# A change to a kernel

A Trainium2 kernel in raw Bass. Each change is traced through the code before it is run; then its result is given, and at the end why.

## The inputs

From the reference program:

~~~python
D_MODEL = 1024
BATCH = 1
SEQ = 512
DEPTH = 2
HEAD_DIM = 64
N_HEADS = D_MODEL // HEAD_DIM
SB_HEADS = N_HEADS // 2
NSA_HEADS = N_HEADS - SB_HEADS
NSA_KV_GROUPS = 2
FOX_HEADS = N_HEADS
CMP_LEN = 32
CMP_STRIDE = 16
SEL_LEN = 64
SEL_TOP = 16
WINDOW = 512
N_BRANCH = 3
Q_BLOCK = 128
ROPE_THETA = 500000.0
ROT_DIM = HEAD_DIM // 4
D_FF = 256 * ((8 * D_MODEL // 3 + 255) // 256)
CONV_WIDTH = 3
NORM_EPS = 1e-6
N_EVEN = (DEPTH + 1) // 2
N_ODD = DEPTH // 2
SB_W = SB_HEADS * HEAD_DIM
NSA_QW = NSA_HEADS * HEAD_DIM
NSA_KVW = NSA_KV_GROUPS * HEAD_DIM
EVEN_SPLITS = (SB_W, SB_W, SB_W, NSA_QW) + (NSA_KVW,) * 6 + (NSA_HEADS * N_BRANCH,)
EVEN_IN = sum(EVEN_SPLITS)
FOX_W = FOX_HEADS * HEAD_DIM
ODD_SPLITS = (FOX_W, FOX_W, FOX_W, FOX_HEADS)
ODD_IN = sum(ODD_SPLITS)
DEPTH_2 = 1
CTX_LEN = 256
GRID_W = 64
NA_HEADS = 8
NA_WIDTH = NA_HEADS * HEAD_DIM
NA_WIN_ROWS = 8
NA_WIN_COLS = 16
GM_GROUPS = 8
GM_CHUNK = 128
GM_WIDTH = D_MODEL // 2
PEER_HEADS = 8
EPS = 1e-6
def setup_inputs(seed=0):
    out = dict(first_inputs(seed))
    for name, value in second_inputs(seed + 1).items():
        if name != "x":
            out[name + "_2"] = value
    return out
def setup_inputs(seed=0):
    import zlib
    import numpy as np
    out = dict(_drawn_inputs(seed))
    spreads = {}
    factors = {'attn_norm': 2.957,
     'ev_cmp_pos_k': 8.0,
     'ffn_conv_b': 3.838,
     'final_norm': 2.691,
     'ctx_2': 6.579,
     'c_ctx_2': 4.355,
     'ada_b_2': 3.747,
     'norm1_g_2': 8.0,
     'norm2_g_2': 192.842,
     'na_rpb_2': 200.0,
     'gm_ln_g_2': 64.0,
     'gm_bs_2': 34.594,
     'w_proj_a_2': 2.861,
     'final_g_2': 178.181}
    for name, (base, spread) in spreads.items():
        noise = np.random.default_rng([zlib.crc32(name.encode()), seed]).standard_normal(out[name].shape)
        drawn = base * np.exp(spread * noise) if base else spread * noise
        out[name] = jnp.asarray(drawn.astype(out[name].dtype))
    for name, factor in factors.items():
        out[name] = (out[name] * factor).astype(out[name].dtype)
    return out
~~~

## The kernel

This version passes the check below. Parts that the changes do not touch are left out, as marked.

~~~python
import itertools
from contextlib import ExitStack
import numpy as np
import concourse.bass as bass
from concourse import mybir
F32 = mybir.dt.float32
F32R = mybir.dt.float32r
U32 = mybir.dt.uint32
ALU = mybir.AluOpType
ACT = mybir.ActivationFunctionType
AX = mybir.AxisListType
P = 128
D = 1024
KT = D // P
T = 512
TT = T // P
DH = 64
FF = 2816
FFT = FF // P
FFH = FFT // 2
# ... lines 21 to 32 left out
NA_BAND = 256
# ... lines 34 to 42 left out
SCALE = 0.125
NEG = -1e30
EPS = 1e-6
COLS = {}
_at = 0
for _name, _n in (("attn_norm", 16), ("ffn_norm", 16), ("final_norm", 8), ("norm1", 8), ("norm2", 8),
                  ("final_g", 8), ("conv_w", 2 * 3 * FFT), ("conv_b", 2 * FFT), ("b_f", 1), ("ada_b", N_ADA),
                  ("ln_g", 4), ("c", 16), ("pe_k", CMP_LEN), ("pe_v", CMP_LEN)):
    COLS[_name] = _at
    _at += _n
N_COLS = _at
# ... lines 54 to 60 stand in the diff
N_TABS = _at
class Signal:
    def __init__(self, nc, stack, name, table, step=1):
        self.name, self.step, self.n = name, step, 0
        self.sem = stack.enter_context(nc.semaphore(name))
        self.known = table.get(name, {})
        self.marks = {}
    def next(self, *event):
        self.n += self.step
        if event:
            self.marks[event] = self.n
        return self.sem, self.step
    def mark(self, *event):
        self.marks[event] = self.n
    def here(self):
        return self.sem, self.n
    def at(self, *event):
        return self.sem, self.known[event] if self.known else 1
# ... lines 79 to 83 left out
    def at(self, u):
        name, n = self.known.get(u, ("act_done", 1))
        return self.signals[name].sem, n
def program(nc, io, table):
    top = ExitStack()
    te, ve, sc, gp, sy = nc.tensor, nc.vector, nc.scalar, nc.gpsimd, nc.sync
# ... lines 90 to 97 left out
    def sb(stack, name, shape, dt=F32):
        return stack.enter_context(nc.sbuf_tensor(name, shape, dt))
    bank = [top.enter_context(nc.psum_tensor(f"bank{b}", [P, 512], F32)) for b in range(8)]
    lin = bank[0:2]
    s_bank, t_bank, o_bank, x_bank = bank[2:4], bank[4:6], bank[6], bank[7]
    o_banks = (o_bank, x_bank)
# ... lines 104 to 111 left out
    ident = sb(top, "ident", [P, P])
# ... lines 113 to 115 left out
    sums = sb(top, "sums", [P, 2 * T])
    acc, nv = sums[:, 0:T], sums[:, T:2 * T]
# ... lines 118 to 122 left out
    def tabs(name, n):
        return io["tabs"][:, TABS[name]:TABS[name] + n]
# ... lines 125 to 150 left out
        U = list(range(a, a + n))
# ... lines 152 to 156 left out
    def split_hi(u):
        if u < n_units:
# ... lines 159 to 162 left out
            sc.activation(w_hi[s][:, 0:n], w_raw[raw_slot[u]][:, 0:n], ACT.Copy).then_inc(*w_hi_made.next(u))
    def split_lo(u):
        if u < n_units:
            s, n = u % 2, width(u)
            ve.wait_ge(*w_hi_made.at(u))
            ve.tensor_tensor(w_lo[s][:, 0:n], w_raw[raw_slot[u]][:, 0:n], w_hi[s][:, 0:n], ALU.subtract).then_inc(*w_lo_made.next(u))
    def split_lo_pool(u):
        if u < n_units:
            s, n = u % 2, width(u)
            gp.wait_ge(*w_hi_made.at(u))
            gp.tensor_tensor(w_lo[s][:, 0:n], w_raw[raw_slot[u]][:, 0:n], w_hi[s][:, 0:n], ALU.subtract).then_inc(*w_lo_made.next(u))
# ... lines 174 to 179 left out
        for low in (False, True):
# ... lines 181 to 194 left out
    def run(steps, n=1 << 30):
        for _ in range(n):
            if next(steps, "ended") == "ended":
                break
# ... lines 199 to 204 left out
    def after(engine, name):
        for s in (pe, dve, act, pool, w_used, w_lo_made):
            sem, n = s.at("end", name)
            if n:
                engine.wait_ge(sem, n)
    def loaded(name):
        return signal(name, 16)
    cols_in, ident_in = loaded("cols_in"), loaded("ident_in")
# ... lines 213 to 253 left out
    def spread_tensor(name, diag, out, n=TT):
# ... lines 255 to 276 left out
    def diagonal(diag, y, n=TT):
# ... lines 278 to 284 left out
    def first_units(name, squares, ua, ub):
        steps = h_unit(ua, lambda k: dve.at("h", name, k))
# ... lines 287 to 289 left out
        steps = h_unit(ub)
# ... lines 291 to 293 left out
    def scaled(dst, lin_part, n=P):
        return ve.tensor_tensor(dst, lin_part, ny[0:n, :], ALU.mult)
# ... lines 296 to 303 left out
                ve.scalar_tensor_tensor(hf[k % 2][:, 0:n], src[:, k, :], gain(k), rows, ALU.mult, ALU.mult).then_inc(*dve.next(name, "scaled", k))
# ... lines 305 to 413 left out
        def gpsimd():
            gp.wait_ge(*act.at("final", "rstd"))
            for k in range(KT):
                gp.wait_ge(*dve.at(name, "scaled", k))
                gp.tensor_scalar(x[:, k, :], x[:, k, :], col("final_norm", k), None, ALU.mult).then_inc(*pool.next())
                gp.wait_ge(*pool.here())
                gp.tensor_tensor(x[:, k, :], x[:, k, :], ny[:, :], ALU.mult).then_inc(*pool.next("final x", k))
# ... lines 421 to 425 left out
    def out_scalar(name, U, then=None, gain=None):
# ... lines 427 to 433 left out
    def out_vector(name, U, then=None, gain=None, by=None):
# ... lines 435 to 444 left out
    def out_proj(name, before, hi, lo, then, gain=None, by=None):
        U = take(KT)
# ... lines 447 to 455 left out
        def gpsimd():
            after(gp, before)
            add_squares_pool(then)
# ... lines 459 to 467 left out
    def turned(v_nat, s, tiles):
        return sc.activation(v_nat, s[:, 0:tiles * P].rearrange("p (j d) -> p j d", j=tiles), ACT.Copy)
    def row_max(S, mx, nm, scale, guard=False):
# ... lines 471 to 473 left out
    def row_scale(Pm, rs, rc, guard=False, gate=None):
# ... lines 475 to 483 left out
    def head_rows(hh):
        return slice(hh * DH, hh * DH + DH)
    def nsa(norm_name, st, o_hi, o_lo):
        names = ("gates", "k_cmp", "v_cmp", "k_sel", "k_win", "v_sel", "v_win")
        U, UQ = dict(zip(names, take(7))), take(4)
# ... lines 489 to 491 left out
        far = sb(st, "nsa_far", [P, P], F32R)
        cfar = sb(st, "cmp_far", [P, TT, 32], F32R)
        ident_r = sb(st, "nsa_ident", [P, P], F32R)
# ... lines 495 to 509 left out
        tab_in, neg_in, cneg_in = loaded("rope_in"), loaded("nsa_neg_in"), loaded("cmp_neg_in")
# ... lines 511 to 518 left out
        Pm = [[[sb(st, f"nsa_p{hh}{m}{b}", [P, w]) for b, w in enumerate(widths)] for m in range(2)] for hh in range(2)]
        ada_w = [sb(st, f"ada_w{b}", [P, KT, 256]) for b in range(2)]
        rows_of = [sb(st, f"ada_rows{b}", [P, 256]) for b in range(2)]
        PT = [[sb(st, f"nsa_pt{hh}{b}", [P, (w + P - 1) // P, P]) for b, w in enumerate(widths)] for hh in range(2)]
# ... lines 523 to 657 left out
        def ada_tensor(g):
            k, half = divmod(g, 2)
            sums = lin[UQ[k // 6] % 2][:, 0:256]
# ... lines 661 to 683 left out
        def ada_vector(p):
            ve.wait_ge(*pe.at("ada turned", 6 * p + 5))
            bias = col("ada_b", 12 * p, 12).unsqueeze(2).to_broadcast([P, 12, 2])
# ... lines 687 to 690 left out
        def place(g):
            m, b = divmod(g, 3)
            p, i = divmod(m, TT)
            return m, b, p, i, (32 if b == 0 else (i + 1) * P)
        def tensor():
            query = None
            for g in range(slots + 3):
# ... lines 698 to 705 left out
                for hh in range(2):
                    rows = head_rows(hh)
                    if g < slots:
                        if m % TT == 0 and b == 0:
                            te.wait_ge(*dve.at("roped", p))
                        if g:
                            te.wait_ge(*act.at("nsa exp", hh, g - 1))
                        key = (kc, keys[0], keys[1])[b]
                        te.matmul(s_bank[hh][:, 0:w], q[p % 2][rows, i * P:(i + 1) * P], key[rows, 0:w], start=True, stop=False)
                for hh in range(2):
                    if g < slots:
                        part, mask = (s_bank[hh][:, 0:32], cfar[:, i, :]) if b == 0 else (s_bank[hh][:, i * P:(i + 1) * P], far[:, :])
                        te.matmul(part, ident_r[:, :], mask, start=False, stop=True).then_inc(*pe.next("nsa scores", hh, g))
                for hh in range(2):
                    if g >= 3:
                        m2, b2, p2, i2, w2 = place(g - 3)
                        te.wait_ge(*dve.at("nsa probs", hh, g - 3))
# ... lines 723 to 725 left out
                        t.then_inc(*pe.next("nsa turned", hh, g - 3))
# ... lines 727 to 735 left out
                if g >= 3:
                    for hh in range(2):
                        te.wait_ge(*act.at("nsa moved", hh, g - 3))
                    if b2 == 0 and i2 == 0 and p2 >= 2:
                        te.wait_ge(*dve.at("nsa out", p2 - 2))
                    for j in range(1 if b2 == 0 else i2 + 1):
                        for hh in range(2):
# ... lines 743 to 746 left out
                            else:
                                t = te.matmul(out, vals[b2 - 1][:, j, rows], PT[hh][b2][:, j, :], start=False, stop=(b2 == 2 and j == i2))
                            if b2 == 0 or j == i2:
                                t.then_inc(*pe.next("nsa sums", hh, g - 3))
        def scalar():
            after(sc, "nsa projections")
            for g in range(slots + 3):
                m, b, p, i, w = place(g)
                if g >= 3:
                    m2, b2, p2, i2, w2 = place(g - 3)
                    for hh in range(2):
                        n = min(P, w2)
                        sc.wait_ge(*pe.at("nsa turned", hh, g - 3))
                        if g >= 6:
                            sc.wait_ge(*pe.at("nsa sums", hh, g - 6))
                        sc.activation(PT[hh][b2][0:n, 0:(w2 + P - 1) // P, :], t_bank[hh][0:n, 0:max(w2, P)].rearrange("p (j q) -> p j q", q=P),
                                      ACT.Copy).then_inc(*act.next("nsa moved", hh, g - 3))
                if g < slots:
                    for hh in range(2):
                        k = 4 * b
                        sc.wait_ge(*dve.at("nsa max", hh, g))
                        if g >= 6:
                            sc.wait_ge(*pe.at("nsa turned", hh, g - 6))
                        sc.activation(Pm[hh][m % 2][b][:, 0:w], s_bank[hh][:, 0:w], ACT.Exp, bias=small[hh][:, k + 1:k + 2], scale=-1.0,
                                      accum_out=small[hh][:, k + 2:k + 3]).then_inc(*act.next("nsa exp", hh, g))
                    if p < 3 and g % 12 == 1:
                        split_hi(UQ[p + 1] + 1)
                if g >= 3 and (g - 3) % 12 == 11:
                    p2 = (g - 3) // 12
                    sc.wait_ge(*pe.at("nsa sums", 1, g - 3))
                    sc.activation(o_hi[:, 4 + p2, :], o_banks[p2 % 2][:, :], ACT.Copy).then_inc(*act.next("nsa out", p2))
        def vector():
            ve.wait_ge(*pool.at("masks"))
            for g in range(slots + 3):
                m, b, p, i, w = place(g)
                if 0 < g <= slots and g % 2 == 0:
                    ada_rows(g // 2 - 1)
                if g < slots:
                    for hh in range(2):
                        S, sm, k = s_bank[hh], small[hh], 4 * b
                        ve.wait_ge(*pe.at("nsa scores", hh, g))
# ... lines 788 to 793 left out
                    for hh in range(2):
                        sm, k = small[hh], 4 * b
                        ve.wait_ge(*act.at("nsa exp", hh, g))
# ... lines 797 to 802 left out
                        Pg = Pm[hh][m % 2][b][:, 0:w]
                        ve.tensor_scalar(Pg, Pg, sm[:, k + 3:k + 4], gates[:, i, c:c + 1], ALU.mult, ALU.mult).then_inc(*dve.next("nsa probs", hh, g))
# ... lines 805 to 815 left out
                if g >= 3 and (g - 3) % 12 == 11:
                    p2 = (g - 3) // 12
                    ve.wait_ge(*act.at("nsa out", p2))
                    ve.tensor_tensor(o_lo[:, 4 + p2, :], o_banks[p2 % 2][:, :], o_hi[:, 4 + p2, :], ALU.subtract).then_inc(*dve.next("nsa out", p2))
# ... lines 820 to 823 left out
        def gpsimd():
            gp.wait_ge(*tab_in.at("in"))
            gp.tensor_tensor(none[:, :], cos[:, 0:256], cos[:, 0:256], ALU.subtract).then_inc(*pool.next("none"))
            gp.memset(kc[:, N_CMP:32], 0.0).then_inc(*pool.next())
            gp.wait_ge(*ident_in.at("in"))
            gp.tensor_copy(ident_r[:, :], ident[:, :]).then_inc(*pool.next())
            gp.wait_ge(*neg_in.at("in"))
            gp.tensor_scalar(far[:, :], q[1][:, 0:P], -1.0, None, ALU.mult).then_inc(*pool.next())
            gp.wait_ge(*cneg_in.at("in"))
            gp.tensor_scalar(cfar[:, :, :], q[1][:, P:2 * P].rearrange("p (t c) -> p t c", t=TT), -1.0, None, ALU.mult).then_inc(*pool.next("masks"))
            after(gp, "nsa projections")
            for k in range(N_ADA // 2):
                if k >= 2:
                    gp.wait_ge(*pe.at("ada", k - 2))
                gp.dma_start(ada_w[k % 2][:, :, :], io["ada_w"][k]).then_inc(*ada_in[k % 2].next(k))
# ... lines 839 to 847 left out
    def pair_scalar(U, buffers, s, name, p):
        v = buffers[2]
# ... lines 850 to 853 left out
        yield
        sc.wait_ge(*pe.at(name, "v turned", p))
        turned(v[s][:, :, :], lin[U[2] % 2], TT).then_inc(*act.next(name, "ready", p))
        bank_of.taken(U[2], act)
    def pair_tensor(U, buffers, name, p):
        vT = buffers[3]
        for n in range(3):
            yield from h_unit(U[n])
# ... lines 862 to 875 stand in the diff
    def stick(before, st, o_hi, o_lo):
        U = [take(3) for _ in range(4)]
        q = [sb(st, f"sb_q{s}", [P, T]) for s in range(2)]
        k = [sb(st, f"sb_k{s}", [P, T]) for s in range(2)]
# ... lines 880 to 1049 stand in the diff
        halves = [(take(2 * FFH), take(KT)) for _ in range(2)]
        g_hi = sb(st, f"g_hi{layer}", [P, FFH, T], F32R)
        g_lo = sb(st, f"g_lo{layer}", [P, FFH, T], F32R)
        a_in = sb(st, f"a_in{layer}", [P, T + 2])
        cv = [sb(st, f"cv{layer}{s}", [P, T]) for s in range(2)]
        gf = sb(st, f"gf{layer}", [P, T])
        bn = sb(st, f"bn{layer}", [P, T])
        g_blocks = [(k, g_hi[:, k, :], g_lo[:, k, :]) for k in range(FFH)]
        def tensor():
# ... lines 1059 to 1066 left out
        def scalar():
            for half, (U, V) in enumerate(halves):
                for f in range(FFH):
# ... lines 1070 to 1077 left out
                    bias = col("conv_b", layer * FFT + half * FFH + f)
                    sc.wait_ge(*dve.at(name, "conv", half, f))
                    sc.activation(cv[1][:, :], cv[0][:, :], ACT.Silu, bias=bias).then_inc(*act.next(name, "silu", half, f))
                    sc.wait_ge(*dve.at(name, "gated", half, f))
                    sc.activation(g_hi[:, f, :], gf[:, :], ACT.Copy).then_inc(*act.next(name, "g hi", half, f))
# ... lines 1083 to 1086 left out
                else:
                    for n, u in enumerate(V):
# ... lines 1089 to 1094 left out
                        sc.activation(hf[1][:, :], x[:, n, :], ACT.Square, scale=col("final_norm", n)).then_inc(*act.next("twin square", n))
        def vector():
            for half, (U, V) in enumerate(halves):
                for f in range(FFH):
# ... lines 1099 to 1109 left out
                    scaled(a_in[:, 2:T + 2], lin[ua % 2][:, :]).then_inc(*dve.next(name, "a", half, f))
# ... lines 1111 to 1120 left out
                    scaled(bn[:, :], lin[ub % 2][:, :]).then_inc(*dve.next(name, "b", half, f))
# ... lines 1122 to 1126 left out
                    ve.tensor_tensor(g_lo[:, f, :], gf[:, :], g_hi[:, f, :], ALU.subtract).then_inc(*dve.next(name, "g", half, f))
# ... lines 1128 to 1131 left out
        def gpsimd():
            after(gp, before)
            gp.wait_ge(*pe.at(norm_name, "sum"))
            if gain is not None:
                add_squares_pool(then)
                return
            gp.memset(acc[:, :], 0.0).then_inc(*pool.next())
            gp.wait_ge(*pool.here())
            gp.memset(nv[:, :], 0.0).then_inc(*pool.next())
            for k in range(KT):
                gp.wait_ge(*act.at("square", then, k))
                gp.wait_ge(*pool.here())
                gp.tensor_tensor(acc[:, :], acc[:, :], hf[0][:, :], ALU.add).then_inc(*pool.next("squares", then, k))
                gp.wait_ge(*act.at("twin square", k))
                gp.tensor_tensor(nv[:, :], nv[:, :], hf[1][:, :], ALU.add).then_inc(*pool.next("twin squares", k))
# ... lines 1147 to 1151 left out
    def fox(norm_name, before, st, o_hi, o_lo):
        uf = take(1)[0]
        U = [take(3) for _ in range(8)]
# ... lines 1155 to 1158 left out
        buffers = (q, k, v, vT)
        neg = sb(st, "fx_neg", [P, P])
        neg_in = loaded("fx_neg_in")
# ... lines 1162 to 1164 left out
        Pm = [[sb(st, f"fx_p{hh}{b}", [P, T]) for b in range(2)] for hh in range(2)]
        PT = [[sb(st, f"fx_pt{hh}{b}", [P, TT, P]) for b in range(2)] for hh in range(2)]
# ... lines 1167 to 1170 left out
        steps = 8 * TT
        def tensor():
# ... lines 1173 to 1176 left out
            turn(vT, lin[U[0][2] % 2], TT).then_inc(*pe.next("fx", "v turned", 0))
            for m in range(steps + 1):
                p, i = divmod(m, TT)
                kw = (i + 1) * P
                if i == 0:
                    more = pair_tensor(U[p + 1], buffers, "fx", p + 1) if p < 7 else iter(())
                for hh in range(2):
                    rows = head_rows(hh)
                    if m < steps:
# ... lines 1186 to 1190 left out
                        if m:
                            te.wait_ge(*act.at("fx exp", hh, m - 1))
# ... lines 1193 to 1195 left out
                        te.matmul(S[:, 0:kw], pick[rows, p, :], cum_lo[rows, 0:kw], start=False, stop=True).then_inc(*pe.next("fx scores", hh, m))
                run(more, 2)
                for hh in range(2):
                    if m:
                        p2, i2 = divmod(m - 1, TT)
# ... lines 1201 to 1219 left out
        def scalar():
# ... lines 1221 to 1237 left out
            for m in range(steps + 1):
                p, i = divmod(m, TT)
                kw = (i + 1) * P
                if i == 0:
                    more = pair_scalar(U[p + 1], buffers, (p + 1) % 2, "fx", p + 1) if p < 7 else iter(())
                if m:
                    p2, i2 = divmod(m - 1, TT)
# ... lines 1245 to 1259 left out
        def vector():
# ... lines 1261 to 1296 left out
            for m in range(steps + 1):
                p, i = divmod(m, TT)
                kw = (i + 1) * P
                if i == 0:
                    more = pair_vector(U[p + 1], buffers, (p + 1) % 2, "fx", p + 1) if p < 7 else iter(())
# ... lines 1302 to 1315 left out
                if m and i == 0:
                    p2 = p - 1
                    ve.wait_ge(*act.at("fx out", p2))
                    ve.tensor_tensor(o_lo[:, p2, :], o_banks[p2 % 2][:, :], o_hi[:, p2, :], ALU.subtract).then_inc(*dve.next("fx out", p2))
        def gpsimd():
            after(gp, before)
            for p in range(8):
                a, b = ident[:, 2 * p:2 * p + 1], ident[:, DH + 2 * p + 1:DH + 2 * p + 2]
                gp.tensor_tensor(pick[:, p, :], a.to_broadcast([P, P]), b.to_broadcast([P, P]), ALU.add).then_inc(*pool.next("fx pick"))
# ... lines 1325 to 1329 left out
    def neighbour(norm_name, before, st, y_hi, y_lo, hc_hi, hc_lo):
        U = [take(3) for _ in range(4)]
# ... lines 1332 to 1336 left out
        bias = [sb(st, f"na_bias{s}", [P, 2, NA_BAND]) for s in range(2)]
        less = [sb(st, f"na_less{s}", [P, 7, NA_BAND]) for s in range(2)]
        mask = sb(st, "na_mask", [P, 3, NA_BAND])
        Pm = [[sb(st, f"na_p{hh}{m}", [P, T]) for m in range(2)] for hh in range(2)]
        PT = [[sb(st, f"na_pt{hh}{m}", [P, TT, P]) for m in range(2)] for hh in range(2)]
# ... lines 1342 to 1345 left out
        steps = 4 * TT
# ... lines 1347 to 1369 left out
        def pair_scalar_ctx(p):
# ... lines 1371 to 1374 left out
            for n, dst in enumerate((q[s][:, :], k[s][:, local], vT[:, local])):
# ... lines 1376 to 1381 left out
                sc.activation(dst.rearrange("p (c r) -> p c r", c=DH), by_column(lin[u % 2][:, :]), ACT.Copy,
                              scale=1.0 if n else -SCALE).then_inc(*act.next("na", "qkv"[n], p))
# ... lines 1384 to 1399 left out
        def tensor():
            run(pair_tensor_ctx(0))
            for m in range(steps + 1):
                p, i = divmod(m, TT)
                if i == 0:
                    more = pair_tensor_ctx(p + 1) if p < 3 else iter(())
# ... lines 1406 to 1416 left out
                if m:
                    p2, i2 = divmod(m - 1, TT)
                    old = (m - 1) % 2
# ... lines 1420 to 1434 left out
        def scalar():
# ... lines 1436 to 1439 left out
            for m in range(steps + 1):
                p, i = divmod(m, TT)
                if i == 0:
                    more = pair_scalar_ctx(p + 1) if p < 3 else iter(())
                run(more, 1)
                if m:
                    old = (m - 1) % 2
# ... lines 1447 to 1458 left out
                if m and i == 0:
                    p2 = p - 1
# ... lines 1461 to 1492 left out
        def gpsimd():
            after(gp, before)
            for edge in (slice(0, NA_EDGE), slice(NA_EDGE + T, NA_CTX)):
                for t in (k[0], k[1], vT):
                    gp.memset(t[:, edge], 0.0).then_inc(*pool.next("na edges"))
            for s in range(2):
                gp.memset(less[s][:, 6, :], 0.0).then_inc(*pool.next())
            gp.wait_ge(*mask_in.at("in"))
            for p in range(4):
                gp.wait_ge(*bias_in[p % 2].at(p))
                if p >= 2:
                    gp.wait_ge(*dve.at("na least", 1, 4 * (p - 1) - 1))
                for edge in range(3):
                    gp.tensor_tensor(less[p % 2][:, 2 * edge:2 * edge + 2, :], mask[:, edge, :].unsqueeze(1).to_broadcast([P, 2, NA_BAND]), bias[p % 2][:, :, :],
                                     ALU.subtract).then_inc(*pool.next("na less", p))
# ... lines 1508 to 1513 left out
        V, U = take(CT), take(CT)
# ... lines 1515 to 1626 left out
        U = [take(3) for _ in range(KT)]
# ... lines 1628 to 1706 left out
        U = take(16)
# ... lines 1708 to 1752 left out
        def gpsimd():
            after(gp, before)
            gp.wait_ge(*w_lo_made.at(U[0]))
            for u in U:
                split_lo_pool(u + 1)
# ... lines 1758 to 1763 left out
        U = take(32)
# ... lines 1765 to 1772 left out
        less = sb(st, "less_last", [P, H8, K16])
# ... lines 1774 to 1895 left out
        def gpsimd():
            after(gp, before)
            gp.wait_ge(*slot16_in.at("in"))
            for i in range(TT):
                if i == 2:
                    first_rows()
                for n in range(8):
                    split_lo_pool(U[8 * i + n] + 1)
                    if n >= 6:
                        heads = slice(0, 4) if n == 6 else slice(4, H8)
                        o = oh[1][:, heads, :, :]
                        gp.wait_ge(*dve.at("places", 1, i))
                        gp.tensor_tensor(o, o, idxf[:, heads, 1, :].unsqueeze(2).to_broadcast([P, 4, K16, K16]), ALU.mult).then_inc(*pool.next("picked", i))
# ... lines 1909 to 1913 left out
    def scatter(before, st, stage, gT, iT, jT, less_g, less_i):
        U = take(16)
        iota = sb(st, "iota", [P, P])
        HOLD = 5
        A = [sb(st, f"oneA{b}", [P, 4, P]) for b in range(HOLD)]
# ... lines 1919 to 1938 left out
        def scalar():
# ... lines 1940 to 1943 left out
            def last_one(s):
                if s < groups:
# ... lines 1946 to 1952 left out
                    sc.activation(A[s % HOLD][:, 3, :], away[s % 2][:, :], ACT.Relu, scale=less_g[:, t:t + 1],
                                  bias=gT[:, t:t + 1]).then_inc(*act.next("last one A", s))
# ... lines 1955 to 1988 left out
        def gpsimd():
            after(gp, before)
            gp.wait_ge(*iota_in.at("in"))
            for s in range(1, groups, 2):
                if s >= HOLD:
                    gp.wait_ge(*pe.at("G", s - HOLD))
                for n in range(4):
                    t = 4 * s + n
                    gp.tensor_scalar(B[s % HOLD][:, n, :], iota[:, :], jT[:, t:t + 1], None, ALU.is_equal).then_inc(*pool.next("one B", s))
# ... lines 1998 to 2029 left out
        e_parts = [[sb(st, f"e_{n}{b}", [P, KT, TD], F32R) for n in ("hi", "lo")] for b in range(2)]
# ... lines 2031 to 2235 left out
        def gpsimd():
            rows = itertools.islice(own_rows(), RING, None)
            for n, kind, slot in rows:
                fetch_row(ring, own_e, n, kind, slot)
            after(gp, before)
            gp.wait_ge(*pe.at("own y"))
            add_squares_pool("peer")
# ... lines 2243 to 2262 left out
    with ExitStack() as st:
        o_hi = sb(st, "o_hi", [P, KT, T], F32R)
        o_lo = sb(st, "o_lo", [P, KT, T], F32R)
        with ExitStack() as s2:
            nsa("attn0", s2, o_hi, o_lo)
        with ExitStack() as s2:
            stick("nsa", s2, o_hi, o_lo)
        out_proj("ev_out", "stick", o_hi, o_lo, "ffn_norm0", ffn_gain[0])
    with ExitStack() as st:
        ffn(0, "ffn_norm0", "ev_out", st, "attn1", attn_gain[1])
    with ExitStack() as st:
        o_hi = sb(st, "fo_hi", [P, KT, T], F32R)
        o_lo = sb(st, "fo_lo", [P, KT, T], F32R)
        with ExitStack() as s2:
            fox("attn1", "ffn0", s2, o_hi, o_lo)
        out_proj("od_out", "fox", o_hi, o_lo, "ffn_norm1", ffn_gain[1])
    with ExitStack() as st:
        cx = sb(st, "ctx_x", [P, KT, CTX])
        cx_in = loaded("ctx_in")
# ... lines 2282 to 2334 left out
def tables():
    t = np.zeros((P, N_TABS), np.float32)
    def put(name, a):
        t[:a.shape[0], TABS[name]:TABS[name] + a.shape[1]] = a
    inv = np.float32(500000.0) ** (-(np.arange(8, dtype=np.float32) * np.float32(2.0) / np.float32(16)))
    for c, s, pos in (("cos", "sin", np.arange(T)), ("cos_cmp", "sin_cmp", np.arange(N_CMP) * 16 + CMP_LEN - 1)):
        ang = (pos.astype(np.float32)[None, :] * inv[:, None]).astype(np.float32).astype(np.float64)
# ... lines 2342 to 2345 left out
                sin[base + half:base + half + 8] = np.sin(ang)
        put(c, cos.astype(np.float32))
        put(s, sin.astype(np.float32))
    perm = np.zeros((P, P), np.float32)
    for base in (0, DH):
        for d in range(8):
            perm[base + 8 + d, base + d] = -1.0
            perm[base + d, base + 8 + d] = 1.0
    put("perm", perm)
# ... lines 2355 to 2362 stand in the diff
        c, other = (first + own_col)[:, None], (first - 8 + off)[None, :]
        start = np.clip(c - 8, 0, DH - 16)
        far = np.where((other >= start) & (other < start + 16), 0.0, -NEG).astype(np.float32)
        masks.append(np.repeat(np.repeat(far, 8, axis=0), 8, axis=1))
    put("na_mask", np.concatenate(masks, 1))
    tok = np.arange(T).reshape(TT, P)
    end = np.arange(32) * 16 + CMP_LEN - 1
    cm = np.where(end[None, None, :] <= tok[:, :, None], 0.0, NEG).astype(np.float32)
    put("cmp_neg", cm.transpose(1, 0, 2).reshape(P, TT * 32))
    put("iota", np.broadcast_to(np.arange(P, dtype=np.float32), (P, P)))
    first = [at + (a - lo) * n for at, lo, hi, n in CAND for a in range(lo, hi)]
    put("slot16", np.broadcast_to(np.array(first + list(range(16)), np.float32), (P, 32)))
    return t
def layout(a):
# ... lines 2377 to 2387 left out
    rows = [wo[0:512]] + [wo[512 + h * DH:512 + (h + 1) * DH] for p in range(4) for h in (p, p + 4)]
# ... lines 2389 to 2409 left out
    U = a["peer_u_2"][0].reshape(PEER_GROUPS, 8, P, KT, P).transpose(0, 1, 4, 3, 2).reshape(PEER_GROUPS, 8, P, D)
# ... lines 2411 to 2414 left out
    rows = {"u_rows": a["peer_u_2"][0].reshape(-1, D), "v_rows": a["peer_v_2"][0].reshape(-1, D)}
    ada = a["ada_w_2"][0].reshape(KT, P, -1, 256).transpose(2, 1, 0, 3)
    out = {**rows, "ada_w": ada, "w8": np.concatenate(u8), "w11": np.concatenate(u11), "tabs": tables()}
# ... lines 2418 to 2420 left out
    cols = np.zeros((P, N_COLS), np.float32)
    def put(name, m):
        cols[:, COLS[name]:COLS[name] + m.shape[1]] = m
    for name, key in (("attn_norm", "attn_norm"), ("ffn_norm", "ffn_norm"), ("final_norm", "final_norm"), ("norm1", "norm1_g_2"),
                      ("norm2", "norm2_g_2"), ("final_g", "final_g_2"), ("conv_w", "ffn_conv_w"), ("conv_b", "ffn_conv_b"),
                      ("ada_b", "ada_b_2"), ("ln_g", "gm_ln_g_2")):
        put(name, by_tile(np.ascontiguousarray(a[key]).reshape(-1)))
    bf = np.zeros((P, 1), np.float32)
    bf[0:16, 0] = bf[DH:DH + 16, 0] = a["od_b_f"][0]
    put("b_f", bf)
    put("c", np.stack([by_tile(a["c_2"].reshape(-1)), by_tile(a["c_ctx_2"])], 2).reshape(P, 16))
    for name, key in (("pe_k", "ev_cmp_pos_k"), ("pe_v", "ev_cmp_pos_v")):
        put(name, np.concatenate([a[key][0].T, a[key][0].T]))
    out["cols"] = cols
    cw = np.zeros((2, P, CMP_LEN, DH), np.float32)
# ... lines 2436 to 2445 left out
    out["bias"] = b.reshape(4, 2, P, NA_BAND).transpose(0, 2, 1, 3)
# ... lines 2447 to 2466 left out
~~~

## The check

Each version is built for the chip and then run in the instruction-level simulator with its race detector on. The run must end, and the outputs must be finite and agree with the reference within bounds. A version can fail by a data race, a semaphore race, a deadlock, NaN or inf, wrong values, a read of memory that it has not written, or a refusal by the build. The simulator fills memory that was never written with NaN and refuses most reads of bytes that still belong to an earlier tile.

## Change 1, to the kernel above

~~~diff
--- before.py
+++ after.py
@@ -54,7 +54,7 @@
 TABS = {}
 _at = 0
 for _name, _n in (("cos", T), ("sin", T), ("cos_cmp", 32), ("sin_cmp", 32), ("perm", P), ("ident", P),
-                  ("causal_neg", P), ("strict_t", P), ("tri", P), ("na_mask", 3 * NA_BAND), ("cmp_neg", TT * 32),
+                  ("causal_neg", P), ("before_neg", P), ("na_mask", 3 * NA_BAND), ("cmp_neg", TT * 32),
                   ("iota", P), ("slot16", 32)):
     TABS[_name] = _at
     _at += _n
@@ -862,14 +862,15 @@
         te.wait_ge(*dve.at(name, "v", p))
         turn(vT, lin[U[2] % 2], TT).then_inc(*pe.next(name, "v turned", p))
         yield
-    def pair_vector(U, buffers, s, name, p):
+    def pair_vector(U, buffers, s, name, p, flip=False):
         q, k, v, vT = buffers
         for n, dst in enumerate((q[s], k[s], vT)):
             yield
             split_lo(U[n] + 1)
             yield
             ve.wait_ge(*w_used.at(U[n]))
-            scaled(dst[:, :], lin[U[n] % 2][:, :]).then_inc(*dve.next(name, "qkv"[n], p))
+            to = dst[:, ::-1] if flip and n else dst[:, :]
+            scaled(to, lin[U[n] % 2][:, :]).then_inc(*dve.next(name, "qkv"[n], p))
             if n < 2:
                 bank_of.taken(U[n], dve)
         yield
@@ -880,170 +881,126 @@
         v = [sb(st, f"sb_v{s}", [P, TT, P]) for s in range(2)]
         vT = sb(st, "sb_vT", [P, T])
         buffers = (q, k, v, vT)
-        strict = sb(st, "strict", [P, P])
-        tri = sb(st, "tri", [P, P])
-        strict_in, tri_in = loaded("strict_in"), loaded("tri_in")
-        ident_r, far, later, rest = (sb(st, f"sb_{n}", [P, P], F32R) for n in ("ident", "far", "later", "rest"))
-        tt = [sb(st, f"sb_t{hh}", [P, T]) for hh in range(2)]
-        ls = [[sb(st, f"sb_ls{hh}{m}", [P, T]) for m in range(2)] for hh in range(2)]
-        lk = [sb(st, f"sb_lk{hh}", [P, T]) for hh in range(2)]
-        lk_hi = [[sb(st, f"sb_lk_hi{hh}{m}", [P, T], F32R) for m in range(2)] for hh in range(2)]
-        lk_lo = [[sb(st, f"sb_lk_lo{hh}{m}", [P, T], F32R) for m in range(2)] for hh in range(2)]
+        neg = sb(st, "sb_neg", [P, P])
+        neg_in = loaded("sb_neg_in")
+        soft = [sb(st, f"sb_soft{hh}", [P, T]) for hh in range(2)]
+        low = [sb(st, f"sb_low{hh}", [P, T]) for hh in range(2)]
+        Pm = [[sb(st, f"sb_p{hh}{b}", [P, T]) for b in range(2)] for hh in range(2)]
+        PT = [[sb(st, f"sb_pt{hh}{b}", [P, TT, P]) for b in range(2)] for hh in range(2)]
         steps = 4 * TT
-        def place(m):
-            p, n = divmod(m, TT)
-            lo = T - (n + 1) * P
-            return p, n, slice(lo, T), slice(lo + P, T), slice(lo, lo + P)
         def tensor():
             after(te, before)
             run(pair_tensor(U[0], buffers, "sb", 0))
             for m in range(steps + 1):
-                p, n, w, behind, diag = place(m)
-                old = (m - 1) % 2
-                if n == 0:
+                p, i = divmod(m, TT)
+                kw = (i + 1) * P
+                if i == 0:
                     more = pair_tensor(U[p + 1], buffers, "sb", p + 1) if p < 3 else iter(())
                 for hh in range(2):
                     rows = head_rows(hh)
                     if m < steps:
-                        if n == 0:
+                        if i == 0:
                             te.wait_ge(*act.at("sb", "ready", p))
                             te.wait_ge(*dve.at("sb", "k", p))
                         if m:
-                            te.wait_ge(*dve.at("sb keep", hh, m - 1))
-                        te.matmul(s_bank[hh][:, w], k[p % 2][rows, diag], q[p % 2][rows, w], start=True, stop=False)
-                for hh in range(2):
-                    if m < steps:
-                        if m == 0:
-                            te.wait_ge(*pool.at("sb tables"))
-                        te.matmul(s_bank[hh][:, diag], ident_r[:, :], far[:, :], start=False, stop=True).then_inc(*pe.next("sb scores", hh, m))
-                for hh in range(2):
-                    if m:
-                        p2, n2, w2, behind2, diag2 = place(m - 1)
-                        hi, lo = lk_hi[hh], lk_lo[hh]
-                        if m >= 2:
-                            te.wait_ge(*dve.at("sb sum", hh, m - 2))
-                        if n2:
-                            te.matmul(t_bank[hh][:, behind2], rest[:, :], hi[m % 2][:, behind2], start=False, stop=False, skip_group_check=True)
-                            te.matmul(t_bank[hh][:, behind2], rest[:, :], lo[m % 2][:, behind2], start=False, stop=False, skip_group_check=True)
-                for hh in range(2):
-                    if m:
-                        hi, lo = lk_hi[hh], lk_lo[hh]
-                        te.wait_ge(*act.at("sb hi", hh, m - 1))
-                        if n2:
-                            te.matmul(t_bank[hh][:, diag2], later[:, :], hi[old][:, diag2], start=False, stop=False, skip_group_check=True)
-                            te.matmul(t_bank[hh][:, behind2], later[:, :], hi[old][:, behind2], start=False, stop=False, skip_group_check=True)
-                        else:
-                            te.matmul(t_bank[hh][:, w2], later[:, :], hi[old][:, w2], start=True, stop=False)
-                        te.wait_ge(*pool.at("sb lo", hh, m - 1))
-                        te.matmul(t_bank[hh][:, w2], later[:, :], lo[old][:, w2], start=False, stop=True, skip_group_check=(n2 > 0)).then_inc(*pe.next("sb after", hh, m - 1))
-                run(more, 4)
+                            te.wait_ge(*dve.at("sb power", hh, m - 1))
+                        te.matmul(s_bank[hh][:, 0:kw], q[p % 2][rows, i * P:(i + 1) * P], k[p % 2][rows, T - kw:T], start=True, stop=True).then_inc(*pe.next("sb scores", hh, m))
                 run(more, 2)
                 if m:
-                    for hh in range(2):
-                        rows = head_rows(hh)
-                        j = TT - 1 - n2
-                        te.wait_ge(*act.at("sb power", hh, m - 1))
-                        if n2 == 0 and p2:
-                            te.wait_ge(*dve.at("sb out", p2 - 1))
-                        t = te.matmul(o_bank[rows, diag2], v[p2 % 2][:, j, rows], ls[hh][old][:, diag2], start=(n2 == 0), stop=False)
-                        if n2:
-                            t = te.matmul(o_bank[rows, behind2], v[p2 % 2][:, j, rows], ls[hh][old][:, behind2], start=False, stop=(j == 0))
-                        t.then_inc(*pe.next("sb sums", hh, m - 1))
-                run(more, 2 if n < TT - 1 else 1 << 30)
+                    p2, i2 = divmod(m - 1, TT)
+                    for hh in range(2):
+                        te.wait_ge(*act.at("sb probs", hh, m - 1))
+                        for j in range(i2 + 1):
+                            t = te.transpose(t_bank[hh][:, j * P:(j + 1) * P], Pm[hh][(m - 1) % 2][:, j * P:(j + 1) * P], ident[:, :])
+                        t.then_inc(*pe.next("sb turned", hh, m - 1))
+                run(more, 2)
+                if m:
+                    for hh in range(2):
+                        te.wait_ge(*act.at("sb moved", hh, m - 1))
+                    if i2 == 0 and p2 >= 2:
+                        te.wait_ge(*dve.at("sb out", p2 - 2))
+                    for j in range(i2 + 1):
+                        for hh in range(2):
+                            rows = head_rows(hh)
+                            t = te.matmul(o_banks[p2 % 2][rows, i2 * P:(i2 + 1) * P], v[p2 % 2][:, TT - 1 - i2 + j, rows], PT[hh][(m - 1) % 2][:, j, :],
+                                          start=(j == 0), stop=(j == i2))
+                            if j == i2:
+                                t.then_inc(*pe.next("sb sums", hh, m - 1))
+                run(more, 3 if i < TT - 1 else 1 << 30)
         def scalar():
             after(sc, before)
-            sc.dma_start(strict[:, :], tabs("strict_t", P)).then_inc(*strict_in.next("in"))
-            sc.dma_start(tri[:, :], tabs("tri", P)).then_inc(*tri_in.next("in"))
+            sc.dma_start(neg[:, :], tabs("before_neg", P)).then_inc(*neg_in.next("in"))
             sc.preload_act_table_set("natural_log_exp_and_others")
             run(pair_scalar(U[0], buffers, 0, "sb", 0))
             for m in range(steps + 1):
-                p, n, w, behind, diag = place(m)
-                if n == 0:
+                p, i = divmod(m, TT)
+                kw = (i + 1) * P
+                if i == 0:
                     more = pair_scalar(U[p + 1], buffers, (p + 1) % 2, "sb", p + 1) if p < 3 else iter(())
                 if m < steps:
                     for hh in range(2):
-                        t = tt[hh]
-                        sc.wait_ge(*pe.at("sb scores", hh, m))
+                        t = soft[hh][:, 0:kw]
+                        sc.wait_ge(*dve.at("sb masked", hh, m))
                         if m:
-                            sc.wait_ge(*dve.at("sb less", hh, m - 1))
-                        sc.activation(t[:, w], s_bank[hh][:, w], ACT.Abs, scale=SCALE).then_inc(*act.next("sb abs", hh, m))
+                            sc.wait_ge(*dve.at("sb left", hh, m - 1))
+                        sc.activation(t, s_bank[hh][:, 0:kw], ACT.Abs, scale=SCALE).then_inc(*act.next("sb abs", hh, m))
                         sc.wait_ge(*act.here())
-                        sc.activation(t[:, w], t[:, w], ACT.Exp, scale=-1.0).then_inc(*act.next("sb exp", hh, m))
+                        sc.activation(t, t, ACT.Exp, scale=-1.0).then_inc(*act.next("sb exp", hh, m))
+                    for hh in range(2):
+                        t = soft[hh][:, 0:kw]
+                        sc.wait_ge(*act.at("sb exp", hh, m))
+                        sc.activation(t, t, ACT.Ln, bias=1.0).then_inc(*act.next("sb log", hh, m))
                 run(more, 1)
-                for hh in range(2):
-                    if m < steps:
-                        sc.wait_ge(*act.at("sb exp", hh, m))
-                        sc.activation(tt[hh][:, w], tt[hh][:, w], ACT.Ln, bias=1.0).then_inc(*act.next("sb log", hh, m))
-                    if m:
-                        w2 = place(m - 1)[2]
-                        l2 = ls[hh][(m - 1) % 2]
-                        sc.wait_ge(*dve.at("sb sum", hh, m - 1))
-                        sc.activation(l2[:, w2], l2[:, w2], ACT.Exp).then_inc(*act.next("sb power", hh, m - 1))
-                for hh in range(2):
-                    if m < steps:
-                        sc.wait_ge(*dve.at("sb keep", hh, m))
-                        if m >= 2:
-                            sc.wait_ge(*pe.at("sb after", hh, m - 1))
-                        sc.activation(lk_hi[hh][m % 2][:, w], lk[hh][:, w], ACT.Copy).then_inc(*act.next("sb hi", hh, m))
-                run(more, 1 if n < TT - 1 else 1 << 30)
-                if m and n == 0:
-                    p2 = p - 1
+                if m:
+                    p2, i2 = divmod(m - 1, TT)
+                    for hh in range(2):
+                        sc.wait_ge(*pe.at("sb turned", hh, m - 1))
+                        sc.activation(PT[hh][(m - 1) % 2][:, 0:i2 + 1, :], t_bank[hh][:, 0:(i2 + 1) * P].rearrange("p (j q) -> p j q", q=P),
+                                      ACT.Copy).then_inc(*act.next("sb moved", hh, m - 1))
+                if m < steps:
+                    for hh in range(2):
+                        pm = Pm[hh][m % 2][:, 0:kw]
+                        sc.wait_ge(*dve.at("sb power", hh, m))
+                        sc.activation(pm, pm, ACT.Exp).then_inc(*act.next("sb probs", hh, m))
+                run(more, 1 if i < TT - 1 else 1 << 30)
+                if m and i == 0:
                     sc.wait_ge(*pe.at("sb sums", 1, m - 1))
-                    sc.activation(o_hi[:, p2, :], o_bank[:, :], ACT.Copy).then_inc(*act.next("sb out", p2))
+                    sc.activation(o_hi[:, p2, :], o_banks[p2 % 2][:, :], ACT.Copy).then_inc(*act.next("sb out", p2))
         def vector():
             after(ve, before)
-            run(pair_vector(U[0], buffers, 0, "sb", 0))
+            run(pair_vector(U[0], buffers, 0, "sb", 0, flip=True))
+            ve.wait_ge(*neg_in.at("in"))
             for m in range(steps + 1):
-                p, n, w, behind, diag = place(m)
-                if n == 0:
-                    more = pair_vector(U[p + 1], buffers, (p + 1) % 2, "sb", p + 1) if p < 3 else iter(())
-                for hh in range(2):
-                    if m:
-                        w2 = place(m - 1)[2]
-                        l2 = ls[hh][(m - 1) % 2]
-                        ve.wait_ge(*pe.at("sb after", hh, m - 1))
-                        ve.tensor_tensor(l2[:, w2], t_bank[hh][:, w2], l2[:, w2], ALU.add).then_inc(*dve.next("sb sum", hh, m - 1))
-                for hh in range(2):
-                    if m < steps:
-                        ve.wait_ge(*act.at("sb abs", hh, m))
-                        if m >= 2:
-                            ve.wait_ge(*pe.at("sb sums", hh, m - 2))
-                        ve.tensor_scalar(ls[hh][m % 2][:, w], s_bank[hh][:, w], SCALE, 0.0, ALU.mult, ALU.min).then_inc(*dve.next("sb min", hh, m))
+                p, i = divmod(m, TT)
+                kw = (i + 1) * P
+                if i == 0:
+                    more = pair_vector(U[p + 1], buffers, (p + 1) % 2, "sb", p + 1, flip=True) if p < 3 else iter(())
+                if m < steps:
+                    for hh in range(2):
+                        ve.wait_ge(*pe.at("sb scores", hh, m))
+                        ve.tensor_tensor(s_bank[hh][:, 0:P], s_bank[hh][:, 0:P], neg[:, :], ALU.add).then_inc(*dve.next("sb masked", hh, m))
+                    for hh in range(2):
+                        ve.wait_ge(*dve.at("sb masked", hh, m))
+                        ve.tensor_scalar(low[hh][:, 0:kw], s_bank[hh][:, 0:kw], -SCALE, 0.0, ALU.mult, ALU.min).then_inc(*dve.next("sb low", hh, m))
                 run(more, 1)
                 if m < steps:
                     for hh in range(2):
-                        l, kk = ls[hh][m % 2], lk[hh]
+                        pm = Pm[hh][m % 2][:, 0:kw]
                         ve.wait_ge(*act.at("sb log", hh, m))
-                        ve.wait_ge(*dve.at("sb min", hh, m))
-                        ve.tensor_tensor(l[:, w], l[:, w], tt[hh][:, w], ALU.subtract).then_inc(*dve.next("sb less", hh, m))
+                        ve.wait_ge(*dve.at("sb low", hh, m))
+                        if m >= 2:
+                            ve.wait_ge(*pe.at("sb turned", hh, m - 2))
+                        ve.tensor_tensor_scan(pm, low[hh][:, 0:kw], soft[hh][:, 0:kw], 0.0, ALU.add, ALU.subtract).then_inc(*dve.next("sb left", hh, m))
                         ve.wait_ge(*dve.here())
-                        if m:
-                            ve.wait_ge(*act.at("sb hi", hh, m - 1))
-                            ve.wait_ge(*pool.at("sb lo", hh, m - 1))
-                        ve.scalar_tensor_tensor(kk[:, w], s_bank[hh][:, w], -SCALE, l[:, w], ALU.mult, ALU.add).then_inc(*dve.next("sb keep", hh, m))
-                run(more, (1, 1, 2, 1 << 30)[n])
-                if m and n == 0:
+                        ve.scalar_tensor_tensor(pm, s_bank[hh][:, 0:kw], SCALE, pm, ALU.mult, ALU.add).then_inc(*dve.next("sb power", hh, m))
+                run(more, (1, 1, 2, 1 << 30)[i])
+                if m and i == 0:
                     p2 = p - 1
                     ve.wait_ge(*act.at("sb out", p2))
-                    ve.tensor_tensor(o_lo[:, p2, :], o_bank[:, :], o_hi[:, p2, :], ALU.subtract).then_inc(*dve.next("sb out", p2))
-        def gpsimd():
-            after(gp, before)
-            gp.wait_ge(*ident_in.at("in"))
-            gp.tensor_copy(ident_r[:, :], ident[:, :]).then_inc(*pool.next())
-            gp.wait_ge(*strict_in.at("in"))
-            gp.tensor_scalar(far[:, :], strict[:, :], -1.0, -NEG, ALU.add, ALU.mult).then_inc(*pool.next())
-            gp.wait_ge(*tri_in.at("in"))
-            gp.tensor_copy(later[:, :], tri[:, :]).then_inc(*pool.next())
-            gp.tensor_scalar(rest[:, :], tri[:, :], -1.0, 1.0, ALU.mult, ALU.add).then_inc(*pool.next("sb tables"))
-            for m in range(steps):
-                w = place(m)[2]
-                for hh in range(2):
-                    gp.wait_ge(*act.at("sb hi", hh, m))
-                    gp.tensor_tensor(lk_lo[hh][m % 2][:, w], lk[hh][:, w], lk_hi[hh][m % 2][:, w], ALU.subtract).then_inc(*pool.next("sb lo", hh, m))
+                    ve.tensor_tensor(o_lo[:, p2, :], o_banks[p2 % 2][:, :], o_hi[:, p2, :], ALU.subtract).then_inc(*dve.next("sb out", p2))
         tensor()
         scalar()
         vector()
-        gpsimd()
         ended("stick")
     def ffn(layer, norm_name, before, st, then, gain=None):
         name = f"ffn{layer}"
@@ -2355,8 +2312,7 @@
     put("ident", np.eye(P, dtype=np.float32))
     r = np.arange(P)
     put("causal_neg", np.where(r[None, :] <= r[:, None], 0.0, NEG).astype(np.float32))
-    put("strict_t", (r[:, None] < r[None, :]).astype(np.float32))
-    put("tri", (r[:, None] > r[None, :]).astype(np.float32))
+    put("before_neg", np.where(P - 1 - r[None, :] < r[:, None], 0.0, NEG).astype(np.float32))
     own_col, off = np.arange(16), np.arange(32)
     masks = []
     for first in (0, 16, DH - 16):
~~~

### Trace

1. Hunks in order.
- TABS: `strict_t` and `tri` give way to `before_neg` (P columns); later offsets move by name.
- `pair_vector`: new `flip`; k and vT are written through `dst[:, ::-1]`.
- `stick` buffers: `neg`, `soft`, `low`, `Pm`, `PT` replace the old ones; new DMA semaphore `sb_neg_in`.
- `tensor`: scores into `s_bank[hh][:, 0:kw]` (banks 2, 3), transposes into `t_bank[hh]` (banks 4, 5), sums into `o_banks[p2 % 2]` (banks 6, 7).
- `scalar`: Abs, Exp, Ln into `soft`; copy `t_bank` to `PT`; Exp on `Pm`; `o_hi`.
- `vector`: mask add in PSUM, `low`, scan, "sb power", `o_lo`.
- `gpsimd` of `stick` is removed, with the marks "sb tables" and "sb lo".
- `tables`: `before_neg`.

2. Mask and indices. Token s of k sits at column T-1-s. At i, `k[rows, T - kw:T]` column c holds token kw-1-c. For i=0 these are tokens 127..0; for i=3, 511..0. In the first P columns the token is iP+127-c and the query is iP+r. The key is strictly earlier when 127-c < r, which is the condition in `before_neg`. Turned block j' of v holds reversed columns j'P onward. Probability block j corresponds to reversed column T-kw+jP, that is block TT-1-i+j. The code has `TT - 1 - i2 + j`: block 3 for i2=0, blocks 0..3 for i2=3. The indices agree.

3. Arithmetic. With z = SCALE·s, `low` = min(-z, 0) and `soft` = ln(1+e^-|z|), so low − soft = log(1−σ(z)). The scan with (add, subtract) from 0.0 gives the inclusive sum from the nearest key backwards. Adding z gives logσ(z) plus the sum over the later keys, as the old code computed. For a masked entry z ≈ −1.25e29: low = 0, soft = ln 1 = 0, and the power exponentiates to 0. Row 0 at i=0 is all zeros and nothing divides by it. Cancellation at large positive z costs only fp32 rounding of z. No NaN arises here.

4. Who touches `s_bank[hh]` in step m?
- PE writes it and increments "sb scores".
- DVE reads and writes `[:, 0:P]`, after `pe.at("sb scores", hh, m)`, and increments "sb masked".
- ACT reads it: `sc.wait_ge(*dve.at("sb masked", hh, m))`, then `sc.activation(t, s_bank[hh][:, 0:kw], ACT.Abs, ...)`.
- DVE reads it: `ve.wait_ge(*dve.at("sb masked", hh, m))`, then `ve.tensor_scalar(low[hh][:, 0:kw], s_bank[hh][:, 0:kw], ...)`.
- DVE reads it again in "sb power", after the scan, which follows `act.at("sb log", hh, m)`.

Is ACT's Abs ordered against DVE's "sb low"? At m=0, let the dve count be d after masked(0,0). Then masked(1,0) is d+1, low(0,0) is d+2 and low(1,0) is d+3. Abs(0,0) waits for dve ≥ d and Abs(1,0) for dve ≥ d+1. Neither waits for d+2 or d+3. The other wait, "sb left" of m−1, is lower still. On the DVE side, no wait on `act` stands between the mask add and "sb low"; the first one is "sb log", after `run(more, 1)`. Both engines are therefore released by the same increment onto bank 2, all 128 partitions, columns 0:128, and likewise onto bank 3.

The old code held the line `ve.wait_ge(*act.at("sb abs", hh, m))` before its `tensor_scalar` read of `s_bank`. The diff removes it, and "sb abs" is still marked but no printed line waits on it by name.

5. Does read against read count? The Trainium skill, page "PSUM — Partial Sum Buffer", states that two different engines on one bank and quadrant at the same time raise a collision error, a ScalarE read with a VectorE read included, and that colliding readers mostly receive wrong data. The pair in step 4 is such a conflict. It is unordered for m = 0 to 15 and both heads, with the width growing to 512 columns at i=3.

6. Remaining order on `s_bank`. The next score matmul waits on `dve.at("sb power", hh, m - 1)`. Power follows left, which waited on "sb log" and hence on Abs, so both readers finish before PE overwrites. The power read is ordered after Abs by the same chain.

7. `t_bank[hh]`. The transposes of step m−1 overwrite what ACT "sb moved" m−2 read. In the previous trip PE ran `te.wait_ge(*act.at("sb moved", hh, m - 1))` for that index, which orders them. ACT's copy waits on "sb turned".

8. `PT[hh][(m-1) % 2]`. Moved(m−1) overwrites the slot read by the sums of m−3. It waits on turned(m−1), a later PE increment than those matmuls. The Trainium skill, page "TensorE: Matmul & The Clock Gate", states that matmuls complete in program order, and a transpose is a matmul, so this is ordered.

9. `Pm`, `soft`, `low`.
- The scan into `Pm[hh][m % 2]` waits on "sb turned" m−2, which itself waited on probs m−2.
- Exp waits on "sb power", and the transposes wait on "sb probs".
- Abs(m) writes `soft` after "sb left" m−1.
- `low`(m) overwrites what scan(m−1) read. `ve.wait_ge(*dve.here())` after that scan closes it.
- `neg` is read after `neg_in.at("in")`.

10. Output banks. p2 = 0..3 use banks 6, 7, 6, 7. Each group has `start=(j == 0)`, and the heads write partitions 0:64 and 64:128, which are separate quadrants. A later start clears bits, not data, so the finished columns stay. Reuse at p2=2 waits on `dve.at("sb out", 0)`, which follows ACT's "sb out". At m=4, 8, 12 and 16 ACT's `p2` equals (m−1)//4 = 0..3. ACT waits on sums(1, m−1), the last matmul. DVE reads after ACT. While bank 6 is read at m=4, PE's next sums go to bank 7.

11. Deadlock. At trip m PE needs power(m−1), probs(m−1) and moved(m−1). ACT issues probs(m−1) in trip m−1, and moved(m−1) in trip m after log(m), which needs masked(m) and so scores(m). PE issues scores(m) before it waits on moved. DVE left(m) needs turned(m−2), issued earlier. No cycle exists among the printed waits. PE now runs 2+2+3 generator steps instead of 4+2+2; the bodies of `h_unit` and part of `pair_scalar` are left out, so that interleave is not checked.

12. Operands and removed block. The mask add has one PSUM tensor input and an fp32 PSUM write, which is legal. The scan's inputs both start at partition 0. The step −1 write in the free dimension stays inside the row. With gpsimd gone, no printed line waits on its marks, and `after` uses the pool's count at "end". `ended` is left out. SBUF holds 12 buffers of 2 KiB per partition plus `neg`, against 16 before, so space shrinks.

13. Weighing. The values, indices and buffer reuse close. The interleave of step 11 is unverified and only a possibility. The unordered ACT and DVE reads of banks 2 and 3 are present on every schedule from m=0, since no semaphore separates them. The forecast is a PSUM bank conflict reported as a race at the first step of `stick`.

Verdict before the run: it fails with a data race (chance of passing: 14 in 100).

### Result

The version failed with a data race.

~~~text
PsumBankConflict: PSUM bank conflict (core 0): Activation READ(bank2) and the earlier DVE READ(bank2) both use PSUM bank 2, partitions 0-31, and nothing orders them: the earlier instruction is DVE instruction #420 and engine Activation is only synchronized with DVE instructions through #418.
Prior Instruction I-4474 : DVE TensorScalarPtr wait:S[dve_done]>=403 out=[dt.float32@sb_low0_set:[[512, 128], [1, 128]]] in=[dt.float32@bank2_set:[[512, 128], [1, 128]], -0.125, 0] op0=AluOpType.mult reverse0=False op1=AluOpType.min reverse1=False apply_transpose=False is_tensor_scalar_addr=False is_scalar_tensor_tensor=False is_tensor_tensor_scan=False negate_second_output=False  update:S[dve_done]++1
Current Instruction I-4060 : ACT Activation wait:S[dve_done]>=403 out=[dt.float32@sb_soft0_set:[[512, 128], [1, 128]]] in=[dt.float32@bank2_set:[[512, 128], [1, 128]], 0, 0.125, 0] func=ActivationFunctionType.Abs  update:S[act_done]++1
~~~

## Trying a fix

Step 4 found it: instruction #420, `sb_low0`, and the Abs into `sb_soft0` both wait for `dve_done` >= 403 and read bank 2, Activation being synchronized only through #418. A repair can order "sb low" after "sb abs" per head; the removed wait does so.

~~~diff
--- before.py
+++ after.py
@@ -982,4 +982,5 @@
                     for hh in range(2):
                         ve.wait_ge(*dve.at("sb masked", hh, m))
+                        ve.wait_ge(*act.at("sb abs", hh, m))
                         ve.tensor_scalar(low[hh][:, 0:kw], s_bank[hh][:, 0:kw], -SCALE, 0.0, ALU.mult, ALU.min).then_inc(*dve.next("sb low", hh, m))
                 run(more, 1)
~~~

Each "sb low" read now follows the Abs of its head, and Abs follows the mask add, so banks 2 and 3 have one reader at a time. The later "sb power" read already follows "sb log". No cycle appears: Abs needs only "sb masked" of this step and "sb left" of the step before. The old code waited at the same point before `run(more, 1)`. The remaining risk is the unprinted generator interleave with the new TensorE counts, or a second fault there. Chance of passing: 78 in 100.

The patched version passed the check.

The patched version passed, so the one added wait cures the fault in the check; it was not run on a chip. It confirms the order between the two reads and gives up their overlap. The forecast's "Abs needs only" is too narrow: ScalarE also has to issue its earlier work first, such as the Exp of "sb probs" of step m − 1, and generator steps whose bodies are left out. No printed line shows another such pair.

## Why change 1 failed

The rule comes from the Trainium skill, page "PSUM — Partial Sum Buffer": two engines on one bank and quadrant at once collide, read against read included. Before the change, `ve.wait_ge(*act.at("sb abs", hh, m))` stood before VectorE's read and kept the two apart. A chip would be harmed when the reads overlap: error status 1004 and mostly wrong read data (not run).

The trace in hindsight. The forecast was right, by the real cause. Step 4 decided it: it listed every access to `s_bank[hh]`, counted the VectorE increments after the mask add, and found the removed "sb abs" wait. Step 5 supplied the read-against-read rule. Step 11 left the `h_unit` and `pair_scalar` interleave open and step 12 rested on the left-out `ended`. The patched version changes no `run(more, ...)` count and adds no `gpsimd` to `stick`, so its pass closes both doubts in the simulator. It also leaves the reversed write, the scan and the indices of steps 2 and 3 unchanged. The trace named no second fault, and the run showed none.

To carry over. When a rewrite lets ScalarE and VectorE both access the same PSUM bank and quadrant, even only to read, check that a wait, direct or through other engines, puts one after the other's completion. A shared wait on the producer alone leaves them unordered, and two reads can then collide. List the waits that the rewrite removes between those readers.
